# A change to a kernel

A Trainium2 kernel in Tile. Each change is traced through the code before it is run; then its result is given, and at the end why.

## The inputs

From the reference program:

~~~python
D_MODEL = 2048
BATCH = 1
SEQ = 256
DEPTH = 2
N_MIXERS = 2
ATT_GROUPS = ((128, 1), (512, 4), (2048, 16))
N_GROUPS = len(ATT_GROUPS)
HEAD_DIM = 128
HEADS_PER_GROUP = D_MODEL // HEAD_DIM
ATT_WIDTH = HEADS_PER_GROUP * HEAD_DIM
A_IN_COLS = 3 * N_GROUPS * ATT_WIDTH + ATT_WIDTH
BLOCK = 128
N_BUCKETS = 32
MAX_DISTANCE = 2048
CONV_WIDTH = 31
CONV_CH = D_MODEL
B_IN_COLS = 3 * CONV_CH
EPS = 1e-6
N_A = (DEPTH + 1) // 2
N_B = DEPTH // 2
kernel_name = "hybrid_dilated_attn_conformer_conv"
_drawn_inputs = setup_inputs
def setup_inputs(seed: int = 0) -> dict:
    key = jax.random.key(seed)
    ks = jax.random.split(key, 16)
    f32 = jnp.float32
    nrm = lambda k, shape, scale: jax.random.normal(k, shape, f32) * scale
    return {
        "x": nrm(ks[0], (BATCH, SEQ, D_MODEL), 1.0),
        "norm_g": 1.0 + nrm(ks[1], (DEPTH, D_MODEL), 0.02),
        "rel_bias": nrm(ks[2], (N_BUCKETS, N_GROUPS * HEADS_PER_GROUP), 0.3),
        "a_w_in": nrm(ks[3], (N_A, D_MODEL, A_IN_COLS), D_MODEL ** -0.5),
        "a_q_gain": 1.0 + nrm(ks[4], (N_A, N_GROUPS, HEAD_DIM), 0.02),
        "a_k_gain": 1.0 + nrm(ks[5], (N_A, N_GROUPS, HEAD_DIM), 0.02),
        "a_w_out": nrm(ks[6], (N_A, ATT_WIDTH, D_MODEL), ATT_WIDTH ** -0.5),
        "b_w_in": nrm(ks[7], (N_B, D_MODEL, B_IN_COLS), D_MODEL ** -0.5),
        "b_b_in": nrm(ks[8], (N_B, B_IN_COLS), 0.02),
        "b_conv_w": nrm(ks[9], (N_B, CONV_WIDTH, CONV_CH), CONV_WIDTH ** -0.5),
        "b_conv_b": nrm(ks[10], (N_B, CONV_CH), 0.02),
        "b_ln_g": 1.0 + nrm(ks[11], (N_B, CONV_CH), 0.02),
        "b_ln_b": nrm(ks[12], (N_B, CONV_CH), 0.02),
        "b_w_out": nrm(ks[13], (N_B, CONV_CH, D_MODEL), CONV_CH ** -0.5),
        "b_b_out": nrm(ks[14], (N_B, D_MODEL), 0.02),
    }
def setup_inputs(seed=0):
    import zlib
    import numpy as np
    out = dict(_drawn_inputs(seed))
    spreads = {}
    factors = {'norm_g': 4.993,
     'a_q_gain': 8.0,
     'a_k_gain': 8.0,
     'b_b_in': 5.621,
     'b_conv_b': 11.226,
     'b_ln_g': 28.649,
     'b_ln_b': 28.76,
     'b_b_out': 23.864}
    for name, (base, spread) in spreads.items():
        noise = np.random.default_rng([zlib.crc32(name.encode()), seed]).standard_normal(out[name].shape)
        drawn = base * np.exp(spread * noise) if base else spread * noise
        out[name] = __import__('jax').numpy.asarray(drawn.astype(out[name].dtype))
    for name, factor in factors.items():
        out[name] = (out[name] * factor).astype(out[name].dtype)
    return out
~~~

## The kernel

This version passes the check below. Parts that the changes do not touch are left out, as marked.

~~~python
import math
from contextlib import ExitStack
import numpy as np
import concourse.bass as bass
import concourse.tile as tile
from concourse import mybir
from concourse.masks import make_identity
from concourse._compat import with_exitstack
F32 = mybir.dt.float32
F32R = mybir.dt.float32r
AF = mybir.ActivationFunctionType
ALU = mybir.AluOpType
AX = mybir.AxisListType
P = 128
D = 2048
S = 256
KT = D // P
NH = 16
NG = 3
DILATION = (1, 4, 16)
WINDOW = (128, 512, 2048)
NSET = 8
CG = 5
TAPS = 31
EPS = 1e-6
NEG = -1.0e30
N_BUCKETS = 32
MAX_DISTANCE = 2048
V_G0, V_G1, V_QG, V_KG, V_BIN = 0, 16, 32, 35, 38
V_CB, V_LG, V_LB, V_BO, V_CW = 86, 102, 118, 134, 150
V_N = V_CW + KT * TAPS
# ... lines 32 to 38 stand in the diff
    bpool = ctx.enter_context(tc.tile_pool(name="bpool", bufs=1))
    dram = ctx.enter_context(tc.tile_pool(name="dram", bufs=1, space=bass.MemoryType.DRAM))
    psum = ctx.enter_context(tc.tile_pool(name="psum", bufs=1, space=bass.MemoryType.PSUM))
# ... lines 42 to 51 stand in the diff
    N_ALL = N_VI + 2 * KT
    LEAD = 3
# ... lines 54 to 76 stand in the diff
        return nc.vector if n % 3 == 1 else nc.gpsimd
    staged = {}
    def new_chunk(n):
        raw = wpool.tile([P, 1024], F32, tag="raw", name=f"raw{n}")
        hi = wpool.tile([P, 1024], F32R, tag="hi", name=f"hi{n}")
        lo = wpool.tile([P, 1024], F32R, tag="lo", name=f"lo{n}")
        staged[n] = hi, lo
        return raw, hi, lo
    def stage(n):
        raw, hi, lo = new_chunk(n)
        if n < 8:
            xr = load_x(n)
        nc.sync.dma_start(raw, source(n))
        nc.scalar.copy(hi, raw)
        if n < 8:
            split_x(n, xr)
        low_engine(n).tensor_tensor(lo, raw, hi.bitcast(F32), op=ALU.subtract)
    vec = cpool.tile([P, V_N], F32, name="vec")
    ident = cpool.tile([P, P], F32, name="ident")
    ones = cpool.tile([P, 1], F32, name="ones")
    nhalf = cpool.tile([P, 4], F32, name="nhalf")
    nc.gpsimd.memset(ones, 1.0)
    nc.gpsimd.memset(nhalf, -0.5)
    def rsqrt_mean(dst, src, count, n):
        nc.gpsimd.tensor_scalar(dst, src, 1.0 / count, EPS, op0=ALU.mult, op1=ALU.add)
        nc.gpsimd.tensor_tensor(dst, dst, nhalf[:, :n], op=ALU.pow)
    xh = bpool.tile([P, KT, S], F32R, tag="xh", name="xh")
    xl = bpool.tile([P, KT, S], F32R, tag="xl", name="xl")
    mixed = {}
    def open_mixed():
        mixed["h"] = bpool.tile([P, NH, S], F32R, tag="yh", name="yh")
        mixed["l"] = bpool.tile([P, NH, S], F32R, tag="yl", name="yl")
    ph1 = ExitStack()
    apool = ph1.enter_context(tc.tile_pool(name="apool", bufs=1))
# ... lines 111 to 114 left out
    def x_split(k, xr):
        g0 = vec[:, V_G0 + k:V_G0 + k + 1]
        nc.scalar.activation(xh[:, k, :], xr, AF.Copy, scale=g0)
        nc.vector.scalar_tensor_tensor(xl[:, k, :], xr, g0, xh[:, k, :].bitcast(F32), op0=ALU.mult, op1=ALU.subtract)
    def load_first():
        xr = apool.tile([P, 2, S], F32, tag="sc", name="xr0", bufs=2)
        raw, hi, lo = new_chunk(0)
        for i in range(2):
            sl = slice(i * 512, (i + 1) * 512)
            nc.sync.dma_start(raw[:, sl], source(0)[:, sl])
            nc.scalar.dma_start(xr[:, i:i + 1], x_perm[:, i:i + 1, :])
            if i == 0:
                nc.scalar.dma_start(vec[:, :V_HEAD], vecs[:, :V_HEAD])
        warm_up()
        for i in range(2):
            sl = slice(i * 512, (i + 1) * 512)
            nc.scalar.copy(hi[:, sl], raw[:, sl])
            x_split(i, xr[:, i, :])
            nc.vector.tensor_tensor(lo[:, sl], raw[:, sl], hi[:, sl].bitcast(F32), op=ALU.subtract)
    def load_x(c):
        xr = apool.tile([P, 2, S], F32, tag=("sc", "pr")[c % 2], name=f"xr{c}", bufs=2)
# ... lines 136 to 140 left out
    def load_tokens(i):
        if i == 0:
            mixed["x"] = bpool.tile([P, 4, D // 2], F32, tag="yh", name="x_tok")
        nc.sync.dma_start(mixed["x"][:, i, :], x_tok[i])
    def token_squares(i):
        xt = mixed["x"][:, i, :]
        nc.scalar.activation(xt, xt, AF.Square, accum_out=ssx[:, i % 2, i // 2:i // 2 + 1])
    def warm_up():
        ps = t_tile("ps_warm")
        for i in range(20):
            nc.tensor.transpose(ps[:, (i % 4) * P:(i % 4 + 1) * P], ident, ident)
        e = cpool.tile([P, 4], F32, name="e_warm")
        nc.scalar.activation(e, nhalf, AF.Exp)
    def token_sums(ps, c0, src):
        for b in range(2):
            nc.tensor.matmul(ps[:, c0 + b:c0 + b + 1], lhsT=src[:, b * P:(b + 1) * P], rhs=ones, start=True, stop=True)
# ... lines 157 to 159 left out
    def first_norm():
        mixed.clear()
        st = cpool.tile([P, 2], F32, name="st_r0")
        nc.vector.tensor_tensor(st, ssx[:, :, 0], ssx[:, :, 1], op=ALU.add)
        rsqrt_mean(r0, st, D, 2)
        nc.gpsimd.tensor_scalar(r0h, r0, 0.5, 0.0, op0=ALU.mult, op1=ALU.add)
        nc.vector.scalar_tensor_tensor(gqk, vec[:, V_QG:V_QG + NG], P ** -0.5, vec[:, V_KG:V_KG + NG],
                                       op0=ALU.mult, op1=ALU.mult)
        nc.sync.dma_start(vec[:, V_HEAD:], vecs[:, V_HEAD:])
    btab = dram.tile([NH, 4096], F32, name="btab")
    brow = {}
    def bias_load(f):
        if f == 0:
            brow["rb"] = apool.tile([N_BUCKETS, NG * NH], F32, name="rb")
            nc.sync.dma_start(brow["rb"], rel)
            brow["oh"] = apool.tile([N_BUCKETS, 1024], F32, tag="bt", name="oh", bufs=2)
            brow["row"] = apool.tile([NH, 1024], F32, tag="bt", name="row", bufs=2)
            brow["oh_r"] = apool.tile([N_BUCKETS, 1024], F32R, tag="pp", name="oh_r", bufs=1)
        nc.sync.dma_start(brow["oh"], onehot[:, f * 1024:(f + 1) * 1024])
        nc.sync.dma_start(brow["row"], bass.AP(tensor=maskrow.tensor, offset=maskrow.offset + f * 1024,
                                               ap=[[0, NH], [1, 1024]]))
    def bias_split(f):
        if f == 0:
            brow["hi"] = apool.tile([N_BUCKETS, NG * NH], F32R, name="rb_hi")
            brow["lo"] = apool.tile([N_BUCKETS, NG * NH], F32R, name="rb_lo")
            nc.scalar.copy(brow["hi"], brow["rb"])
            nc.vector.tensor_tensor(brow["lo"], brow["rb"], brow["hi"].bitcast(F32), op=ALU.subtract)
        nc.scalar.copy(brow["oh_r"], brow["oh"])
    def bias_rows(f, half):
        ps = t_tile(f"ps_b{f}_{half}")
        for g, c0, c1 in (((0, 0, 512),), ((1, 0, 256), (2, 256, 512)))[half]:
            for i, part in enumerate(("hi", "lo")):
                nc.tensor.matmul(ps[:NH, c0:c1], lhsT=brow[part][:, g * NH:(g + 1) * NH],
                                 rhs=brow["oh_r"][:, half * 512 + c0:half * 512 + c1], start=i == 0, stop=i == 1)
        row = brow["row"][:, half * 512:(half + 1) * 512]
        nc.vector.tensor_tensor(row, ps[:NH, :], row, op=ALU.add)
# ... lines 196 to 204 left out
    def load_bias(head):
        bt = apool.tile([P, 2, 512], F32, tag="bt", name=f"bt{head}", bufs=2)
        base = btab[:, :]
        for f in range(4):
            src = bass.AP(tensor=base.tensor, offset=base.offset + head * 4096 + f * 1024,
# ... lines 210 to 214 left out
    def project(n):
        hi, lo = staged.pop(n)
        cg, kc = divmod(n, 8)
        if kc == 0:
            acc_a[cg] = [acc_tile(f"acc{cg}_{b}") for b in range(2)]
        acc = acc_a[cg]
        order = [(b, p) for b in range(2) for p in range(3)]
        if n < 8:
            order.sort(key=lambda x: x[1])
        for i in range(2):
            k = kc * 2 + i
            wh, wl = hi[:, i * 512:(i + 1) * 512], lo[:, i * 512:(i + 1) * 512]
            for b, p in order:
                sl = slice(b * P, (b + 1) * P)
# ... lines 229 to 237 left out
    def qk_sums(hs, g):
        acc = acc_a[hs * CG + g]
        for b in range(2):
            n = f"{hs}_{g}_{b}"
            sq = apool.tile([P, 4, P], F32, tag="sq", name=f"sq{n}", bufs=2)
# ... lines 243 to 249 left out
    def qk_norm(hs, g):
        acc = acc_a.pop(hs * CG + g)
# ... lines 252 to 256 left out
    def qk_turn(hs, g, b):
        ps = t_tile(f"psq{hs}_{g}_{b}").rearrange("p (c d) -> p c d", c=4)
# ... lines 259 to 262 left out
    def qk_split(hs, g, b):
# ... lines 264 to 266 left out
        ps = sets[hs].pq.pop((g, b))
        sl = slice(b * P, (b + 1) * P)
        qh, ql, kh, kl = qk[:, 0:2, 0, sl], qk[:, 0:2, 1, sl], qk[:, 2:4, 0, sl], qk[:, 2:4, 1, sl]
        nc.scalar.copy(qh, ps[:, 0:2])
        nc.scalar.activation(kh, ps[:, 2:4], AF.Copy, scale=gqk[:, g:g + 1])
        nc.vector.tensor_tensor(ql, ps[:, 0:2], qh.bitcast(F32), op=ALU.subtract)
        nc.vector.scalar_tensor_tensor(kl, ps[:, 2:4], gqk[:, g:g + 1], kh.bitcast(F32), op0=ALU.mult, op1=ALU.subtract)
    def v_split(hs, part, width):
        acc = acc_a[hs * CG + 3 + part]
        out_ = []
        for b in range(2):
            vh = apool.tile([P, width], F32R, tag=f"vh{part}", name=f"vh{hs}_{part}_{b}", bufs=2)
            vl = apool.tile([P, width], F32R, tag=f"vl{part}", name=f"vl{hs}_{part}_{b}", bufs=2)
            nc.scalar.activation(vh, acc[b][:, :width], AF.Copy, scale=r0[:, b:b + 1])
            nc.vector.scalar_tensor_tensor(vl, acc[b][:, :width], r0[:, b:b + 1], vh.bitcast(F32),
                                           op0=ALU.mult, op1=ALU.subtract)
            out_.append((vh, vl))
        if part == 0:
            sets[hs].v01 = out_
        else:
            sets[hs].v2 = out_
    def z_take(hs):
        acc = acc_a.pop(hs * CG + 4)
        sets[hs].zs = []
        for b in range(2):
            zs = apool.tile([P, S], F32, tag="zs", name=f"zs{hs}_{b}", bufs=2)
            nc.scalar.activation(zs, acc[b][:, 256:512], AF.Copy, scale=r0h[:, b:b + 1])
            sets[hs].zs.append(zs)
    def z_gate(hs, b):
        zs = sets[hs].zs[b]
        e = apool.tile([P, S], F32, tag="e", name=f"e{hs}_{b}", bufs=2)
        nc.scalar.activation(e, zs, AF.Tanh)
        nc.vector.scalar_tensor_tensor(zs, e, 1.0, zs, op0=ALU.add, op1=ALU.mult)
    class Unit:
        pass
    def scores(u):
        sl = slice(u.b * P, (u.b + 1) * P)
        u.ps = bank("s", f"s{u.n}", 1)
        u.py = t_tile(f"sy{u.n}").rearrange("p (g c k) -> p g c k", g=2, c=2)
        q, k = u.set.qk[0][:, u.h], u.set.qk[0][:, 2 + u.h]
        for n, (i, j) in enumerate(((0, 0), (0, 1), (1, 0))):
            nc.tensor.matmul(u.ps[:, :S], lhsT=q[:, i, sl], rhs=k[:, j, :], start=n == 0, stop=n == 2)
        for g in range(2):
            q, k = u.set.qk[1 + g][:, u.h], u.set.qk[1 + g][:, 2 + u.h]
            nc.tensor.matmul(u.py[:, g], lhsT=q[:, 0, sl], rhs=k[:, :, sl], start=True, stop=False, skip_group_check=True)
            nc.tensor.matmul(u.py[:, g, 0, :], lhsT=q[:, 1, sl], rhs=k[:, 0, sl], start=False, stop=True,
                             skip_group_check=True)
    def softmax(u):
        sc = apool.tile([P, 512], F32, tag="sc", name=f"sc{u.n}", bufs=2)
        u.m = apool.tile([P, 4], F32, tag="m", name=f"m{u.n}", bufs=4)
        bias = biases[u.head][:, u.b, :].rearrange("p (s i) -> p s i", s=8)[:, :, ::-1]
        s8 = sc.rearrange("p (s i) -> p s i", s=8)
        s4 = sc[:, S:].rearrange("p (g k) -> p g k", g=2)
        nc.vector.tensor_tensor(s8[:, 0:4], u.ps[:, :S].rearrange("p (s i) -> p s i", s=4), bias[:, 0:4], op=ALU.add)
        nc.vector.tensor_tensor(s8[:, 4:8].rearrange("p (g s) i -> p g s i", g=2),
                                u.py[:, :, 0, :].rearrange("p g (s i) -> p g s i", s=2),
                                bias[:, 4:8].rearrange("p (g s) i -> p g s i", g=2), op=ALU.add)
        nc.vector.tensor_tensor(s4, s4, u.py[:, :, 1, :], op=ALU.add)
        nc.vector.tensor_reduce(u.m[:, 1:2], sc, op=ALU.max, axis=AX.X, negate=True)
        u.pr = apool.tile([P, 4, P], F32, tag="pr", name=f"pr{u.n}", bufs=2)
        nc.scalar.activation(u.pr.rearrange("p a b -> p (a b)"), sc, AF.Exp, bias=u.m[:, 1:2], accum_out=u.m[:, 2:3])
    def weigh(u):
        nc.vector.reciprocal(u.m[:, 3:4], u.m[:, 2:3])
        zs = u.set.zs[u.b][:, u.h * P:(u.h + 1) * P]
        nc.vector.tensor_scalar(zs, zs, u.m[:, 3:4], None, op0=ALU.mult)
    def turn(u):
        u.pt = t_tile(f"pt{u.n}").rearrange("p (c q) -> p c q", c=4)
        for c in range(4):
            nc.tensor.transpose(u.pt[:, c, :], u.pr[:, c, :], ident)
    def split(u):
        if u.b == 0:
            u.set.pp[u.h] = apool.tile([P, 4, 4, P], F32R, tag="pp", name=f"pp{u.n}", bufs=1)
        pp = u.set.pp[u.h]
        hi, lo = pp[:, :, 1 + u.b, :], pp[:, :, 3 * u.b, :]
        nc.scalar.copy(hi, u.pt)
        nc.vector.tensor_tensor(lo, u.pt, hi.bitcast(F32), op=ALU.subtract)
    def values(st, h):
        pp, v01, v2 = st.pp.pop(h), st.v01, st.v2
        st.po = bank("o", f"o{st.hs}_{h}", 1)
        po = st.po
        cs = slice(h * P, (h + 1) * P)
        for i in range(2):
            vh, vl = v01[i]
            nc.tensor.matmul(po, lhsT=vh[:, cs], rhs=pp[:, i, :, :], start=i == 0, stop=False, skip_group_check=True)
            nc.tensor.matmul(po[:, P:3 * P], lhsT=vl[:, cs], rhs=pp[:, i, 1:3, :], start=False, stop=False,
                             skip_group_check=True)
        for b in range(2):
            q0 = (1 + b) * P
            for i, ((vh, vl), col) in enumerate(((v01[b], 2 + h), (v2[b], h))):
                cs = slice(col * P, (col + 1) * P)
                nc.tensor.matmul(po[:, 2 * b * P:2 * (b + 1) * P], lhsT=vh[:, cs], rhs=pp[:, 2 + i, 2 * b:2 * b + 2, :],
                                 start=False, stop=False, skip_group_check=True)
                nc.tensor.matmul(po[:, q0:q0 + P], lhsT=vl[:, cs], rhs=pp[:, 2 + i, 1 + b, :],
                                 start=False, stop=i == 1, skip_group_check=True)
    def gated(st, h):
        po = st.po.rearrange("p (c q) -> p c q", c=4)
        xs = apool.tile([P, 2, P], F32, tag="xs", name=f"xs{st.hs}_{h}", bufs=1)
        st.y = apool.tile([P, 2, P], F32, tag="y", name=f"y{st.hs}_{h}", bufs=2)
        nc.scalar.copy(xs, po[:, 0:4:3, :])
        nc.vector.tensor_tensor(st.y, po[:, 1:3, :], xs, op=ALU.add)
        nc.vector.tensor_tensor(st.y, st.y, st.gz.pop(h), op=ALU.mult)
    def y_split(st, h):
        head = 2 * st.hs + h
        src = st.y.rearrange("p b (f i) -> p (b f) i", f=2)
        if not mixed:
            open_mixed()
        hi = mixed["h"][:, head, :].rearrange("p (i f) -> p f i", f=4)
        lo = mixed["l"][:, head, :].rearrange("p (i f) -> p f i", f=4)
        nc.scalar.copy(hi, src)
        nc.vector.tensor_tensor(lo, src, hi.bitcast(F32), op=ALU.subtract)
    def z_turn(st, h):
        st.pz[h] = t_tile(f"pz{st.hs}_{h}")
        for b in range(2):
            nc.tensor.transpose(st.pz[h][:, b * P:(b + 1) * P], st.zs[b][:, h * P:(h + 1) * P], ident)
    def z_put(st, h):
        st.gz[h] = apool.tile([P, 2, P], F32, tag="gz", name=f"gz{st.hs}_{h}", bufs=2)
        nc.scalar.copy(st.gz[h].rearrange("p b q -> p (b q)"), st.pz.pop(h)[:, :2 * P])
    for hs in range(NSET):
        n0 = hs * CG * 8
        last = hs == NSET - 1
        for h in range(2):
            at(n0 + 34 + 2 * h, load_bias, 2 * hs + h)
        for g in range(NG):
            e = n0 + g * 8 + 7
            if e == 7:
                at(e + 4, first_norm)
                e += 4
            at(e + 1, qk_sums, hs, g)
            at(e + 3, qk_norm, hs, g)
            late = 2 * (hs > 0 and g == 0)
            at(e + late + 4, qk_turn, hs, g, 0)
            at(e + late + 5, qk_split, hs, g, 0)
            at(e + 3 * late // 2 + 5, qk_turn, hs, g, 1)
            at(e + 3 * late // 2 + 6, qk_split, hs, g, 1)
        at(n0 + 32, v_split, hs, 0, 512)
        e = n0 + 39
        at(e + 1 - last, v_split, hs, 1, 256)
        at(e + 1 - last, z_take, hs)
        at(e + 2 + last, z_gate, hs, 0)
        at(e + 3 + 2 * last, z_gate, hs, 1)
        for i in range(4):
            u = Unit()
            u.set, u.h, u.b, u.head, u.n = sets[hs], i // 2, i % 2, 2 * hs + i // 2, f"{hs}_{i}"
            t = e + 1 + 2 * i if last else e + 3 + 3 * i
            for dt, fn in ((0, scores), (1, softmax), (2, weigh), (3, turn), (4, split)):
                at(t + dt, fn, u)
            if u.b == 1:
                at(t + 5, values, sets[hs], u.h)
                if last and u.h == 0:
                    t += 2
                at(t + 4, z_turn, sets[hs], u.h)
                at(t + 5, z_put, sets[hs], u.h)
# ... lines 419 to 548 stand in the diff
        before = [i for i, x in enumerate(line) if x[0] == ("merge", j - 2)]
        first = (("first", j), 0.0, conv_first, (j, u, cw, c))
        if before:
            line.insert(before[0] + 1, first)
        else:
            conv_first(j, u, cw, c)
        for t in range(2, TAPS):
# ... lines 556 to 563 stand in the diff
        nc.vector.scalar_tensor_tensor(c[t % 2], u[:, t:t + S], vec[:, cw + t:cw + t + 1], c[t % 2],
                                       op0=ALU.mult, op1=ALU.add)
    def conv_merge(j, c):
        half = f.pool.tile([P, S], F32, tag="half", name=f"half{j}", bufs=2)
        if j <= HALF_J:
            nc.scalar.copy(half, c[1])
        else:
# ... lines 571 to 619 stand in the diff
        nc.vector.tensor_tensor(vv, st[:, :2], st[:, :2], op=ALU.mult)
        nc.vector.tensor_tensor(vv, st[:, 2:4], vv, op=ALU.subtract)
        f.rn = f.pool.tile([P, 4], F32, name="rn")
        rsqrt_mean(f.rn[:, :2], vv, 1, 2)
# ... lines 624 to 642 stand in the diff
    def norm_silu(q):
        for i in range(2):
            j = 2 * q + i
            nc.scalar.activation(f.nq[q][:, i, :], f.nq[q][:, i, :], AF.Silu, scale=vec[:, V_LG + j:V_LG + j + 1],
                                 bias=vec[:, V_LB + j:V_LB + j + 1])
    def norm_gate(q):
        js = slice(2 * q, 2 * q + 2)
        nc.vector.tensor_tensor(f.nq[q], f.nq[q], f.gate[:, js, :], op=ALU.mult)
    def norm_high(q):
        js = slice(2 * q, 2 * q + 2)
        nc.scalar.copy(f.bh[:, js, :], f.nq[q])
# ... lines 654 to 697 stand in the diff
        stage(n)
    for n in range(N_ALL):
        f.n = n
        if n + LEAD < N_ALL:
            stage(n + LEAD)
        if n < N_A:
            project(n)
        elif n < N_WO:
            project_out(n, N_A, mixed["h"], mixed["l"], "wo")
        elif n < N_VI:
            project_b(n)
        else:
            project_out(n, N_VI, f.bh, f.bl, "vo")
# ... lines 711 to 717 stand in the diff
    ratio = np.log(d / np.float32(half)).astype(np.float32) / np.float32(math.log(MAX_DISTANCE / half))
    large = half + (ratio * np.float32(N_BUCKETS - half)).astype(np.int32)
    return np.where(dist < half, dist, np.minimum(large, N_BUCKETS - 1))
def _bias_constants():
    onehot = np.zeros((N_BUCKETS, 4, 8, 128), np.float32)
    mask = np.full((4, 8, 128), NEG, np.float32)
    for f in range(4):
        for s in range(8):
            g = 0 if s < 4 else 1 if s < 6 else 2
            fk = s if s < 4 else 2 * (f // 2) + s % 2
            dil, win = DILATION[g], WINDOW[g]
            for j in range(127):
                dist = 4 * (j - 63) + f - fk
                if dist >= 0 and dist % dil == 0 and dist <= win:
# ... lines 732 to 743 stand in the diff
    from concourse.bass_utils import run_bass_kernel_spmd as _run
    a = {k: np.asarray(v) for k, v in inputs.items()}
    x = a["x"][0]
# ... lines 747 to 753 stand in the diff
        cols(a["norm_g"][0]), cols(a["norm_g"][1]), a["a_q_gain"][0].T, a["a_k_gain"][0].T,
        cols(a["b_b_in"][0]), cols(a["b_conv_b"][0]), cols(a["b_ln_g"][0]), cols(a["b_ln_b"][0]),
        cols(a["b_b_out"][0]),
        a["b_conv_w"][0].reshape(TAPS, KT, P).transpose(2, 1, 0).reshape(P, KT * TAPS)], axis=1)
    arrays["rel"] = a["rel_bias"]
    arrays["onehot"], arrays["maskrow"] = _bias_constants()
    w = a["a_w_in"][0].reshape(D, 10, NSET, 2 * P)
    order = [0, 1, 3, 4, 6, 7, 2, 5, 8, 9]
    w = np.stack([w[:, o] for o in order], axis=2)
# ... lines 763 to 778 stand in the diff
~~~

## The check

Each version is built for the chip and then run in the instruction-level simulator with its race detector on. The run must end, and the outputs must be finite and agree with the reference within bounds. A version can fail by a data race, a semaphore race, a deadlock, NaN or inf, wrong values, a read of memory that it has not written, or a refusal by the build. The simulator fills memory that was never written with NaN and refuses most reads of bytes that still belong to an earlier tile. Tile gives a tile its slot at its first write; tiles of one tag take their slots in the order in which the code first writes them, while other ready work may be reordered; a deadlock over slots is found when the kernel is built.

## Change 1, to the kernel above

~~~diff
--- before.py
+++ after.py
@@ -32,7 +32,7 @@
 V_HEAD = V_BIN
 @with_exitstack
 def hybrid_kernel(ctx: ExitStack, tc: tile.TileContext, x_perm, x_tok, x_nat, vecs, rel, onehot, maskrow,
-                  w_in, w_out, v_in, v_out, out):
+                  w_in, w_out, v_in, v_out, b_out, out):
     nc = tc.nc
     cpool = ctx.enter_context(tc.tile_pool(name="cpool", bufs=1))
     wpool = ctx.enter_context(tc.tile_pool(name="wpool", bufs=5))
@@ -42,10 +42,16 @@
     ctx.enter_context(tc.manual_schedule())
     def bank(tag, name, bufs):
         return psum.tile([P, 512], F32, tag=tag, name=name, bufs=bufs)
+    turns = {"acc": 0, "t": 0}
+    ring = [0, 1, 2, 3]
     def acc_tile(name):
-        return bank("acc", name, 4)
-    def t_tile(name):
-        return bank("t", name, 2)
+        turns["acc"] += 1
+        return bank(f"acc{ring[turns['acc'] % len(ring)]}", name, 1)
+    def t_tile(name, i=None):
+        if i is None:
+            turns["t"] += 1
+            i = turns["t"] % 2
+        return bank(f"t{i}", name, 1)
     N_A = NSET * CG * 8
     N_WO = N_A + 2 * KT
     N_VI = N_WO + 6 * KT
@@ -54,23 +60,18 @@
     steps = {}
     def at(n, fn, *args):
         steps.setdefault(n, []).append((fn, args))
-    units, z_next = [], 0
-    for j in range(KT):
-        units += [2 * j, 2 * j + 1]
-        if j % 2 and j > 2:
-            units.append(32 + z_next)
-            z_next += 1
-    units += [32 + j for j in range(z_next, KT)]
+    NGLU = 8
+    NB = 12
     def source(n):
         if n < N_A:
             return w_in[n]
         if n < N_WO:
             return w_out[n - N_A]
         if n < N_VI:
-            return v_in[2 * units[(n - N_WO) // 2] + (n - N_WO) % 2]
+            return v_in[n - N_WO]
         return v_out[n - N_VI]
     def low_engine(n):
-        if n < N_WO + 8:
+        if n < N_WO + 12:
             return nc.gpsimd if N_A + 3 <= n < N_A + 16 else nc.vector
         if n < N_VI - 3:
             return nc.gpsimd
@@ -419,130 +420,155 @@
                 at(t + 6 - (last and u.h == 0), gated, sets[hs], u.h)
                 at(t + 7 - (last and u.h == 0), y_split, sets[hs], u.h)
     oacc = {}
+    def three(acc, xh_, xl_, wh, wl, first, last):
+        nc.tensor.matmul(acc, lhsT=xh_, rhs=wh, start=first, stop=False)
+        nc.tensor.matmul(acc, lhsT=xl_, rhs=wh, start=False, stop=False)
+        nc.tensor.matmul(acc, lhsT=xh_, rhs=wl, start=False, stop=last)
+    def pair(accs, hi, lo, kc, mh, ml, blocks_first):
+        order = [(i, b) for i in range(2) for b in range(2)]
+        if blocks_first:
+            order.sort(key=lambda x: x[1])
+        for i, b in order:
+            k, cs, ts = 2 * kc + i, slice(i * 512, (i + 1) * 512), slice(b * P, (b + 1) * P)
+            three(accs[b], mh[:, k, ts], ml[:, k, ts], hi[:, cs], lo[:, cs], k == 0, k == KT - 1)
     def project_out(n, n0, mh, ml, tag):
         hi, lo = staged.pop(n)
         m = n - n0
         if m < KT:
             if m == 0:
-                oacc["w"] = [acc_tile(f"{tag}w{i}") for i in range(4)]
-            for ct in range(8):
-                acc = oacc["w"][ct // 2][:, (ct % 2) * S:(ct % 2 + 1) * S]
-                wh, wl = hi[:, ct * P:(ct + 1) * P], lo[:, ct * P:(ct + 1) * P]
-                nc.tensor.matmul(acc, lhsT=wh, rhs=mh[:, m, :], start=m == 0 and ct % 2 == 0, stop=False,
-                                 skip_group_check=True)
-                nc.tensor.matmul(acc, lhsT=wh, rhs=ml[:, m, :], start=False, stop=False, skip_group_check=True)
-                nc.tensor.matmul(acc, lhsT=wl, rhs=mh[:, m, :], start=False, stop=m == KT - 1, skip_group_check=True)
-                oacc[ct] = acc
-        else:
-            ct, half = 8 + (m - KT) // 2, m % 2
-            if half == 0:
-                oacc[ct] = acc_tile(f"{tag}{ct}")[:, :S]
-            products(oacc[ct], hi, lo, half, mh, ml)
-    def products(acc, hi, lo, half, mh, ml):
-        for i in range(8):
-            k = half * 8 + i
-            wh, wl = hi[:, i * P:(i + 1) * P], lo[:, i * P:(i + 1) * P]
-            nc.tensor.matmul(acc, lhsT=wh, rhs=mh[:, k, :], start=k == 0, stop=False)
-            nc.tensor.matmul(acc, lhsT=wh, rhs=ml[:, k, :], start=False, stop=False)
-            nc.tensor.matmul(acc, lhsT=wl, rhs=mh[:, k, :], start=False, stop=k == KT - 1)
+                for cg in range(2):
+                    oacc[cg] = [acc_tile(f"{tag}{cg}_{b}") for b in range(2)]
+            for cg in range(2):
+                cs = slice(cg * 512, (cg + 1) * 512)
+                for b in range(2):
+                    ts = slice(b * P, (b + 1) * P)
+                    three(oacc[cg][b], mh[:, m, ts], ml[:, m, ts], hi[:, cs], lo[:, cs], m == 0, m == KT - 1)
+            return
+        cg, kc = divmod(m, 8)
+        if kc == 0:
+            oacc[cg] = [acc_tile(f"{tag}{cg}_{b}") for b in range(2)]
+        pair(oacc[cg], hi, lo, kc, mh, ml, kc == 7)
     f = Set()
     def load_residual():
-        f.x1 = bpool.tile([P, KT, S], F32, tag="xh", name="x1")
+        f.x1 = bpool.tile([P, 2, D], F32, tag="xh", name="x1")
         for q in range(4):
-            at(N_A + 1 + 2 * q, nc.sync.dma_start, f.x1[:, q * 4:(q + 1) * 4, :], x_nat[:, q * 4:(q + 1) * 4, :])
+            sl = slice(q * 512, (q + 1) * 512)
+            at(N_A + 1 + 2 * q, nc.sync.dma_start, f.x1[:, :, sl], x_nat[:, :, sl])
     def open_second():
         ph1.close()
         f.pool = ctx.enter_context(tc.tile_pool(name="fpool", bufs=1))
         f.hh = f.pool.tile([P, KT, S], F32R, name="hh")
         f.hl = f.pool.tile([P, KT, S], F32R, name="hl")
-        f.gate = f.pool.tile([P, KT, S], F32, name="gate")
+        f.bo = f.pool.tile([P, 2 * D], F32, tag="gate", name="bo")
         f.d = bpool.tile([P, KT, S], F32, tag="xl", name="d")
-        f.ss1 = f.pool.tile([P, S], F32, name="ss1")
-        f.r1 = f.pool.tile([P, S], F32, name="r1")
+        f.ss1 = f.pool.tile([P, 2, 4], F32, name="ss1")
         f.mu = f.pool.tile([P, S], F32, name="mu")
-        f.usum = f.pool.tile([P, S], F32, name="usum")
-        f.dsum = f.pool.tile([P, S], F32, name="dsum")
-        f.qsum = f.pool.tile([P, S], F32, name="qsum")
-    def residual(ct):
-        nc.vector.tensor_tensor(f.x1[:, ct, :], oacc.pop(ct), f.x1[:, ct, :], op=ALU.add)
-    def square_sum(ct):
-        if ct == 0:
-            nc.scalar.activation(f.ss1, f.x1[:, ct, :], AF.Square)
-            return
-        sq = f.pool.tile([P, S], F32, tag="sq1", name=f"sq1_{ct}", bufs=2)
-        nc.scalar.activation(sq, f.x1[:, ct, :], AF.Square)
-        (nc.vector if ct == KT - 1 else nc.gpsimd).tensor_tensor(f.ss1, f.ss1, sq, op=ALU.add)
-    def h_split(ct):
-        g1 = vec[:, V_G1 + ct:V_G1 + ct + 1]
-        nc.scalar.activation(f.hh[:, ct, :], f.x1[:, ct, :], AF.Copy, scale=g1)
-        nc.vector.scalar_tensor_tensor(f.hl[:, ct, :], f.x1[:, ct, :], g1, f.hh[:, ct, :].bitcast(F32),
-                                       op0=ALU.mult, op1=ALU.subtract)
+        f.sb = f.pool.tile([P, 512], F32, name="sb")
+    def residual(cg):
+        for b in range(2):
+            xs = f.x1[:, b, cg * 512:(cg + 1) * 512]
+            nc.vector.tensor_tensor(xs, oacc[cg][b], xs, op=ALU.add)
+        oacc.pop(cg)
+    def square_sum(cg):
+        for b in range(2):
+            sq = f.pool.tile([P, 512], F32, tag="ev", name=f"sq1_{cg}_{b}", bufs=4)
+            nc.scalar.activation(sq, f.x1[:, b, cg * 512:(cg + 1) * 512], AF.Square, accum_out=f.ss1[:, b, cg:cg + 1])
+    def x_turn(q):
+        f.pt[q] = t_tile(f"px{q}").rearrange("p (c t) -> p c t", c=2)
+        for c in range(2):
+            for b in range(2):
+                ct = 2 * q + c
+                nc.tensor.transpose(f.pt[q][:, c, b * P:(b + 1) * P], f.x1[:, b, ct * P:(ct + 1) * P], ident)
+    def h_split(q):
+        ps = f.pt.pop(q)
+        for c in range(2):
+            ct = 2 * q + c
+            g1 = vec[:, V_G1 + ct:V_G1 + ct + 1]
+            nc.scalar.activation(f.hh[:, ct, :], ps[:, c], AF.Copy, scale=g1)
+            nc.vector.scalar_tensor_tensor(f.hl[:, ct, :], ps[:, c], g1, f.hh[:, ct, :].bitcast(F32),
+                                           op0=ALU.mult, op1=ALU.subtract)
+    f.pt = {}
     at(N_A, load_residual)
     at(N_A + 14, open_second)
-    for ct in range(KT):
-        if ct < 8:
-            at(N_A + KT - 1, residual, ct)
-            at(N_A + KT + ct // 2, h_split, ct)
-            at(N_A + KT + ct // 2, square_sum, ct)
-        else:
-            e = N_A + KT + 2 * (ct - 8) + 1
-            at(e, residual, ct)
-            at(e, h_split, ct)
-            at(e, square_sum, ct)
+    for cg, e in enumerate((N_A + 15, N_A + 15, N_A + 23, N_A + 31)):
+        at(e, residual, cg)
+        e += 2 * (cg == 1)
+        at(e + 1, square_sum, cg)
+        for i in range(2):
+            at(e + 1 + i, x_turn, 2 * cg + i)
+            at(e + 2 + i, h_split, 2 * cg + i)
     def spread(ps, c0, col):
         for b in range(2):
             nc.tensor.matmul(ps[:, c0 + b * P:c0 + (b + 1) * P], lhsT=col[:, b:b + 1].to_broadcast([P, P]), rhs=ident,
                              start=True, stop=True)
     def r1_sums():
-        f.ps = acc_tile("ps_r1")
-        token_sums(f.ps, 0, f.ss1)
         st = f.pool.tile([P, 2], F32, name="st_r1")
-        nc.vector.tensor_copy(st, f.ps[:, :2])
-        f.rc = f.pool.tile([P, 2], F32, name="rc_r1")
-        rsqrt_mean(f.rc, st, D, 2)
-    def r1_spread():
-        spread(f.ps, S, f.rc)
-        nc.scalar.copy(f.r1, f.ps[:, S:2 * S])
-    at(N_WO, r1_sums)
-    at(N_WO + 1, r1_spread)
-    acc_b = {}
+        nc.vector.tensor_reduce(st, f.ss1, op=ALU.add, axis=AX.X)
+        f.r1 = f.pool.tile([P, 2], F32, name="r1")
+        rsqrt_mean(f.r1, st, D, 2)
+    def bias_fetch():
+        nc.sync.dma_start(f.bo[:, :D], bass.AP(tensor=b_out.tensor, offset=b_out.offset, ap=[[0, P], [1, D]]))
+    def bias_add(b):
+        nc.vector.tensor_tensor(f.x1[:, b, :], f.x1[:, b, :], f.bo[:, :D], op=ALU.add)
+        if b == 1:
+            f.gate = f.pool.tile([P, KT, S], F32, tag="gate", name="gate")
+    at(N_WO + 1, r1_sums)
+    at(N_WO - 4, bias_fetch)
+    at(N_WO + 4, bias_add, 0)
+    at(N_WO + 6, bias_add, 1)
+    acc_b, ev_b, ps_g = {}, {}, {}
     def project_b(n):
         hi, lo = staged.pop(n)
-        i, half = divmod(n - N_WO, 2)
-        if half == 0:
-            acc_b[units[i]] = acc_tile(f"b{units[i]}")[:, :S]
-        products(acc_b[units[i]], hi, lo, half, f.hh, f.hl)
+        g, kc = divmod(n - N_WO, 8)
+        if kc == 0:
+            if g == 0:
+                ring[:] = [i for i in ring if i != 3]
+                open_convolution()
+            acc_b[g] = [acc_tile(f"b{g}_{b}") for b in range(2)]
+        pair(acc_b[g], hi, lo, kc, f.hh, f.hl, kc in (0, 7))
+    def open_convolution():
+        f.sums = bank("acc3", "sums", 1)
+        f.u = []
+        for i in range(2):
+            u = bpool.tile([P, 8, TAPS - 1 + S], F32, tag=("yh", "yl")[i], name=f"u{i}")
+            nc.gpsimd.memset(u[:, :, :TAPS - 1], 0.0)
+            f.u += [u[:, j, :] for j in range(8)]
+    def take_group(g):
+        accs = acc_b.pop(g)
+        ev_b[g] = []
+        for b in range(2):
+            ev = f.pool.tile([P, 512], F32, tag="ev", name=f"ev{g}_{b}", bufs=4)
+            nc.scalar.activation(ev, accs[b], AF.Copy, scale=f.r1[:, b:b + 1])
+            ev_b[g].append(ev)
+    def turn_group(g, part, t):
+        ps = ps_g[g, part] = t_tile(f"pg{g}_{part}", t).rearrange("p (c t) -> p c t", c=2)
+        for c in range(2):
+            for b in range(2):
+                ct = 2 * part + c
+                nc.tensor.transpose(ps[:, c, b * P:(b + 1) * P], ev_b[g][b][:, ct * P:(ct + 1) * P], ident)
     line = []
     HALF_J = 6
+    CHUNK = 2.72
     clock = [0.0]
     def busy(us):
         clock[0] += us
     def run_line(now):
         clock[0] = max(clock[0], now)
-        while line and clock[0] < now + 2.64:
+        while line and clock[0] < now + CHUNK:
             cost, fn, args = line.pop(0)[1:]
             fn(*args)
             busy(cost)
-    def glu_gate(j):
-        f.tg = f.pool.tile([P, S], F32, tag="tg", name=f"tg{j}", bufs=2)
-        nc.vector.tensor_tensor(f.tg, acc_b.pop(2 * j + 1), f.r1, op=ALU.mult)
-        bg = V_BIN + 16 + j
-        nc.scalar.activation(f.tg, f.tg, AF.Sigmoid, bias=vec[:, bg:bg + 1])
-        busy(0.34)
-    def glu_value(j):
-        f.ta = acc_b.pop(2 * j)
-        nc.vector.tensor_tensor(f.ta, f.ta, f.r1, op=ALU.mult)
-        busy(0.34)
-    def glu(j):
-        u = f.pool.tile([P, TAPS - 1 + S], F32, tag="u", name=f"u{j}", bufs=3)
-        nc.gpsimd.memset(u[:, :TAPS - 1], 0.0)
-        nc.vector.scalar_tensor_tensor(u[:, TAPS - 1:], f.ta, vec[:, V_BIN + j:V_BIN + j + 1], f.tg,
-                                       op0=ALU.add, op1=ALU.mult)
-        busy(0.4)
-        if j == 0:
-            conv_line(j, u)
-        else:
-            at(f.n + 1, conv_line, j, u)
+    def glu(g):
+        pa, pg = ps_g.pop((g, 0)), ps_g.pop((g, 1))
+        ev_b.pop(g)
+        for c in range(2):
+            j = 2 * g + c
+            tg = f.pool.tile([P, S], F32, tag="tg", name=f"tg{j}", bufs=2)
+            nc.scalar.activation(tg, pg[:, c], AF.Sigmoid, bias=vec[:, V_BIN + 16 + j:V_BIN + 17 + j])
+            nc.vector.scalar_tensor_tensor(f.u[j][:, TAPS - 1:], pa[:, c], vec[:, V_BIN + j:V_BIN + j + 1], tg,
+                                           op0=ALU.add, op1=ALU.mult)
+            busy(0.4)
+            at(f.n + 1, conv_line, j, f.u[j])
     def conv_line(j, u):
         c = []
         cw = V_CW + j * TAPS
@@ -556,8 +582,8 @@
             line.append((("tap", j), 0.4, conv_tap, (u, cw, c, t)))
         line.append((("merge", j), 0.7, conv_merge, (j, c)))
     def conv_first(j, u, cw, c):
-        tags = (("s", "o"), ("t", "t"))[j % 2]
-        c += [bank(tags[i], f"c{j}_{i}", 2 if tags[i] == "t" else 1)[:, :S] for i in range(2)]
+        ps = bank(("s", "o")[j % 2], f"c{j}", 1)
+        c += [ps[:, :S], ps[:, S:]]
         nc.scalar.activation(c[0], u[:, 0:S], AF.Identity, scale=vec[:, cw:cw + 1], bias=vec[:, V_CB + j:V_CB + j + 1])
         nc.scalar.activation(c[1], u[:, 1:1 + S], AF.Copy, scale=vec[:, cw + 1:cw + 2])
     def conv_tap(u, cw, c, t):
@@ -571,49 +597,57 @@
             nc.vector.tensor_tensor(half, c[1], f.mu, op=ALU.subtract)
         nc.vector.tensor_tensor(f.d[:, j, :], c[0], half, op=ALU.add)
         if j == 0:
-            nc.gpsimd.tensor_copy(f.usum, f.d[:, 0, :])
+            nc.scalar.copy(f.sums[:, S:], f.d[:, 0, :])
         elif j < HALF_J:
-            nc.gpsimd.tensor_tensor(f.usum, f.usum, f.d[:, j, :], op=ALU.add)
+            nc.vector.tensor_tensor(f.sums[:, S:], f.sums[:, S:], f.d[:, j, :], op=ALU.add)
+            busy(0.36)
             if j == HALF_J - 1:
-                at(f.n + 2, mid_sums)
-                at(f.n + 4, mid_spread)
+                nc.scalar.copy(f.sb[:, :S], f.sums[:, S:])
+                n = f.n + 2
+                while (n - N_WO) % 8 not in (3, 4):
+                    n += 1
+                at(n, mid_sums)
+                at(n + 2, mid_spread)
         elif j == HALF_J:
             nc.vector.tensor_tensor(f.d[:, :j + 1, :], f.d[:, :j + 1, :], f.mu[:, None, :].to_broadcast([P, j + 1, S]),
                                     op=ALU.subtract)
             busy(2.2)
-            at(f.n + 1, gather, 0)
-            at(f.n + 2, gather, j)
-            for i in range(1, j):
-                at(f.n + 2 + 4 * i, gather, i)
+            for i in (0, j, *range(1, j)):
+                squares(i)
         else:
-            gather(j)
-            if j == KT - 1:
-                at(f.n + 1, ln_sums)
+            squares(j)
     def mid_sums():
-        f.ps = acc_tile("ps_mid")
-        token_sums(f.ps, 0, f.usum)
+        f.ps = t_tile("ps_mid", 0)
+        token_sums(f.ps, 0, f.sb[:, :S])
         f.mc = f.pool.tile([P, 2], F32, name="mc")
         nc.vector.tensor_scalar(f.mc, f.ps[:, :2], 1.0 / (HALF_J * P), None, op0=ALU.mult)
     def mid_spread():
         spread(f.ps, S, f.mc)
         nc.scalar.copy(f.mu, f.ps[:, S:2 * S])
-    def gather(j):
+    def squares(j):
         d = f.d[:, j, :]
-        eng = nc.vector if j == KT - 1 else nc.gpsimd
         if j == 0:
-            nc.scalar.activation(f.qsum, d, AF.Square)
+            nc.scalar.activation(f.sums[:, :S], d, AF.Square)
             return
         sq = f.pool.tile([P, S], F32, tag="sq1", name=f"lsq{j}", bufs=2)
         nc.scalar.activation(sq, d, AF.Square)
-        eng.tensor_tensor(f.qsum, f.qsum, sq, op=ALU.add)
         if j == HALF_J:
-            nc.gpsimd.tensor_copy(f.dsum, d)
-        elif j > HALF_J:
-            eng.tensor_tensor(f.dsum, f.dsum, d, op=ALU.add)
+            nc.scalar.copy(f.sums[:, S:], d)
+        before = [i for i, x in enumerate(line) if x[0][0] == "sum"]
+        place = before[-1] + 2 if before else 3
+        line.insert(min(place, len(line)), (("sum", j), 0.75 if j > HALF_J else 0.4, gather, (j, sq)))
+    def gather(j, sq):
+        out_ = f.sb if j == KT - 1 else f.sums
+        if j > HALF_J:
+            nc.vector.tensor_tensor(out_[:, S:], f.sums[:, S:], f.d[:, j, :], op=ALU.add)
+        nc.vector.tensor_tensor(out_[:, :S], f.sums[:, :S], sq, op=ALU.add)
+        if j == KT - 1:
+            ring[:] = [0, 1, 2, 3]
+            at(f.n + 1, ln_sums)
     def ln_sums():
-        f.ps = acc_tile("ps_ln")
-        token_sums(f.ps, 0, f.dsum)
-        token_sums(f.ps, 2, f.qsum)
+        f.ps = t_tile("ps_ln", 0)
+        token_sums(f.ps, 0, f.sb[:, S:])
+        token_sums(f.ps, 2, f.sb[:, :S])
         st = f.pool.tile([P, 4], F32, name="st_ln")
         nc.vector.tensor_scalar(st, f.ps[:, :4], 1.0 / D, None, op0=ALU.mult)
         vv = f.pool.tile([P, 2], F32, name="vv")
@@ -624,19 +658,19 @@
         nc.vector.scalar_tensor_tensor(f.rn[:, 2:4], st[:, :2], -1.0, f.rn[:, :2], op0=ALU.mult, op1=ALU.mult)
         at(f.n + 1, ln_spread)
     def ln_spread():
-        f.rnb = t_tile("ps_rn").rearrange("p (a b) -> p a b", a=2)
+        f.rnb = t_tile("ps_rn", 0).rearrange("p (a b) -> p a b", a=2)
         spread(f.rnb[:, 0, :], 0, f.rn[:, 0:2])
         spread(f.rnb[:, 1, :], 0, f.rn[:, 2:4])
         f.bh = bpool.tile([P, KT, S], F32R, tag="yh", name="bh")
         f.bl = bpool.tile([P, KT, S], F32R, tag="yl", name="bl")
         f.nq = {}
         for q in range(KT // 2):
-            t = max(f.n + 1 + q, N_VI + 2 * q - 8)
-            for dt, fn in enumerate((norm, norm_silu, norm_gate, norm_high, norm_low)):
+            t = max(f.n + 1 + 3 * q // 2, N_VI + 2 * q - 6)
+            for dt, fn in ((0, norm), (0, norm_silu), (1, norm_gate), (1, norm_high), (2, norm_low)):
                 at(t + dt, fn, q)
     def norm(q):
         js = slice(2 * q, 2 * q + 2)
-        uq = f.nq[q] = bank(("s", "o", "t")[q % 3], f"nq{q}", 1 if q % 3 < 2 else 2).rearrange("p (a b) -> p a b", a=2)
+        uq = f.nq[q] = bank(("s", "o")[q % 2], f"nq{q}", 1).rearrange("p (a b) -> p a b", a=2)
         for i in range(2):
             nc.vector.tensor_tensor((f.d[:, js, :], uq)[i], f.d[:, js, :], f.rnb[:, i:i + 1, :].to_broadcast([P, 2, S]),
                                     op=(ALU.mult, ALU.add)[i])
@@ -654,44 +688,33 @@
     def norm_low(q):
         js = slice(2 * q, 2 * q + 2)
         nc.vector.tensor_tensor(f.bl[:, js, :], f.nq.pop(q), f.bh[:, js, :].bitcast(F32), op=ALU.subtract)
-    def z_scale(j):
-        nc.vector.tensor_tensor(f.gate[:, j, :], acc_b.pop(32 + j), f.r1, op=ALU.mult)
-        busy(0.34)
-    def z_silu(j):
-        nc.scalar.activation(f.gate[:, j, :], f.gate[:, j, :], AF.Silu, bias=vec[:, V_BIN + 32 + j:V_BIN + 33 + j])
-    def add_bias(j):
-        nc.scalar.activation(f.x1[:, j, :], f.x1[:, j, :], AF.Identity, bias=vec[:, V_BO + j:V_BO + j + 1])
-    glu_end = 0
-    for i, un in enumerate(units):
-        e = N_WO + 2 * i + 1
-        if un >= 32:
-            at(e + (i < len(units) - 1), z_scale, un - 32)
-        elif un % 2 == 0:
-            at(e + 1, glu_value, un // 2)
+    def z_silu(g, part):
+        ps = ps_g.pop((g, part))
+        for c in range(2):
+            j = 4 * (g - NGLU) + 2 * part + c
+            nc.scalar.activation(f.gate[:, j, :], ps[:, c], AF.Silu, bias=vec[:, V_BIN + 32 + j:V_BIN + 33 + j])
+    for g in range(NB):
+        e = N_WO + 8 * g + 7
+        at(e, take_group, g)
+        if g < NGLU:
+            at(e + 1, turn_group, g, 1, 1)
+            at(e + 1, turn_group, g, 0, 0)
+            at(e + 2, glu, g)
         else:
-            late = 0 if un == 1 else 1
-            at(e + late, glu_gate, un // 2)
-            at(e + late + 1, glu, un // 2)
-            glu_end = e + late + 1
-    for i, un in enumerate(units):
-        e = N_WO + 2 * i + 1
-        if un >= 32:
-            j = un - 32
-            at(max(e + 2, glu_end + 2 + j // 2), z_silu, j)
-    for j in range(KT):
-        at(N_WO + 12 + 3 * j, add_bias, j)
-    def store(ct):
-        o = f.pool.tile([P, S], F32, tag="ob", name=f"ob{ct}", bufs=8)
-        nc.vector.tensor_tensor(o, oacc.pop(ct), f.x1[:, ct, :], op=ALU.add)
-        if ct == KT - 1:
-            nc.sync.dma_start(out[ct], o)
-        else:
-            at(f.n + 1, nc.sync.dma_start, out[ct], o)
-    for ct in range(KT):
-        if ct < 8:
-            at(N_VI + KT - 1, store, ct)
-        else:
-            at(N_VI + KT + 2 * (ct - 8) + 1, store, ct)
+            for part in range(2):
+                at(e + 1 + 2 * part, turn_group, g, part, 1)
+                at(e + 2 + 2 * part, z_silu, g, part)
+    def store(cg):
+        accs = oacc.pop(cg)
+        for b in range(2):
+            o = f.pool.tile([P, 512], F32, tag="ev", name=f"ob{cg}_{b}", bufs=4)
+            for h in range(1 + (cg == 3 and b == 1)):
+                sl = slice(h * S, (h + 1) * S) if cg == 3 and b == 1 else slice(0, 512)
+                c0 = cg * 512
+                nc.vector.tensor_tensor(o[:, sl], accs[b][:, sl], f.x1[:, b, c0 + sl.start:c0 + sl.stop], op=ALU.add)
+                (nc.sync, nc.scalar)[h].dma_start(out[b * P:(b + 1) * P, c0 + sl.start:c0 + sl.stop], o[:, sl])
+    for cg, m in enumerate((15, 15, 23, 31)):
+        at(N_VI + m, store, cg)
     make_identity(nc, ident)
     load_first()
     for n in range(1, LEAD):
@@ -711,7 +734,7 @@
         for fn, args in steps.pop(n, ()):
             fn(*args)
         if N_WO <= n:
-            run_line(2.64 * (n - N_WO))
+            run_line(CHUNK * (n - N_WO))
 def _bucket(dist):
     half = N_BUCKETS // 2
     d = np.maximum(dist, 1).astype(np.float32)
@@ -732,12 +755,11 @@
                     mask[f, s, j] = 0.0
                     onehot[int(_bucket(np.array(dist))), f, s, j] = 1.0
     return onehot.reshape(N_BUCKETS, 4096), mask.reshape(1, 4096)
-def _tiles(w):
-    c = w.shape[1] // P
-    return w.reshape(2, 8, P, c, P).transpose(3, 0, 2, 1, 4).reshape(c, 2, P, 1024)
+def _groups(w):
+    c = w.shape[1]
+    return w.reshape(8, 2, P, c, 512).transpose(3, 0, 2, 1, 4).reshape(c * 8, P, 1024)
 def _out_chunks(w):
-    rows = w[:, :1024].reshape(KT, P, 1024)
-    return np.concatenate([rows, _tiles(w[:, 1024:]).reshape(KT, P, 1024)])
+    return np.concatenate([w[:, :1024].reshape(KT, P, 1024), _groups(w[:, 1024:].reshape(D, 2, 512))])
 def kernel(**inputs):
     import concourse.bacc as _bacc
     import concourse.tile as _tile
@@ -747,7 +769,7 @@
     arrays = {}
     arrays["x_perm"] = x.reshape(64, 4, KT, P).transpose(3, 2, 1, 0).reshape(P, KT, S)
     arrays["x_tok"] = x.reshape(64, 4, D).transpose(1, 0, 2).reshape(2, P, 2, D // 2).transpose(2, 0, 1, 3).reshape(4, P, D // 2)
-    arrays["x_nat"] = x.reshape(S, KT, P).transpose(2, 1, 0)
+    arrays["x_nat"] = x.reshape(2, P, D).transpose(1, 0, 2)
     def cols(v):
         return v.reshape(-1, P).T
     arrays["vecs"] = np.concatenate([
@@ -763,16 +785,17 @@
     w = w.reshape(8, 2, P, NSET, CG, 512).transpose(3, 4, 0, 2, 1, 5)
     arrays["w_in"] = w.reshape(NSET * CG * 8, P, 1024)
     arrays["w_out"] = _out_chunks(a["a_w_out"][0])
-    vi = a["b_w_in"][0].reshape(D, 3, KT, P)
-    ag = vi[:, :2].transpose(0, 2, 1, 3).reshape(D, 2 * D)
-    arrays["v_in"] = _tiles(np.concatenate([ag, vi[:, 2].reshape(D, D)], axis=1)).reshape(96, P, 1024)
+    vi = a["b_w_in"][0].reshape(D, 3, 8, 2 * P)
+    ag = vi[:, :2].transpose(0, 2, 1, 3).reshape(D, 8, 512)
+    arrays["v_in"] = _groups(np.concatenate([ag, vi[:, 2].reshape(D, 4, 512)], axis=1))
     arrays["v_out"] = _out_chunks(a["b_w_out"][0])
+    arrays["b_out"] = a["b_b_out"]
     arrays = {k: np.ascontiguousarray(v) for k, v in arrays.items()}
     nc = _bacc.Bacc("TRN2", target_bir_lowering=False, num_devices=1)
     args = [nc.dram_tensor(k, v.shape, mybir.dt.from_np(v.dtype), kind="ExternalInput").ap() for k, v in arrays.items()]
-    args.append(nc.dram_tensor("out_t", (KT, P, S), F32, kind="ExternalOutput").ap())
+    args.append(nc.dram_tensor("out_t", (S, D), F32, kind="ExternalOutput").ap())
     with _tile.TileContext(nc) as tc:
         hybrid_kernel(tc, *args)
     r = _run(nc, [arrays], core_ids=[0])
     got = np.asarray(r.results[0]["out_t"])
-    return np.ascontiguousarray(got.reshape(D, S).T)[None]
+    return got[None]
~~~

### Trace

1. Hunks in order.
   - Signature: gains `b_out`.
   - Banks: `acc` with 4 bufs becomes `acc0..acc3` through `ring`; `t` with 2 bufs becomes `t0`, `t1`.
   - `units` is dropped, `v_in` is read in plain order, and `low_engine` moves its bound.
   - Output projections: now token-major, `[128 tokens, 512 columns]`, one bank per token block.
   - Residual: `x1` is `[P, 2, D]`, tag `xh`. `bo` shares tag `gate`. `ss1` and `r1` shrink. `x_turn` transposes through `t`.
   - `project_b`: 12 groups of 8 chunks. `sums` takes `acc3`, and `u` takes tags `yh`/`yl`.
   - `ev` (4 bufs), `turn_group` and `glu` per group; `CHUNK` is 2.72.
   - Convolution: both halves share one bank, `s` or `o`.
   - Merge and sums: `mid_sums` moves to a chosen step; `gather` becomes line entries.
   - Norm, silu and store timings; host layouts; output shape `(S, D)`.

2. PSUM count: `acc0..3`, `t0`, `t1`, `s`, `o` are eight banks of 2 KiB, the whole of PSUM per partition. It fits exactly.

3. Can fixed alternation of `t` deadlock in the first phase? Each new t tile needs the one two before it released. Steps relative to a period: scores at 2, 5, 8, 11; turns at 5, 8, 11, 14; z turns at 9 and 15; the next set's `qk_turn` at 13 and 15. At 9, `split` of pt1 is listed before `z_turn`, which takes pt1's bank. At 14, pt3 takes py3's bank, read at 12. At 15, `z_turn` takes the bank that `qk_split` freed at 14, and `qk_turn` takes pt3's bank after its `split` in the same step. For the last set, step 48 takes py3's bank, read at 47. The printed steps have no cycle; the bias callers are left out.

4. `acc` ring: the first phase makes 80 tiles, `wo` turns 81 to 88, with tags 1,2,3,0,1,2,3,0. Group 0 of `project_b` takes turns 89 and 90, modulo 3: acc2 and acc0, whose residuals were read at N_A+23 and N_A+31. `sums` on acc3 is first written at merge 0, after `wo3_0` was read. Closed by `residual` at `N_A + 31`.

5. Weight layouts. `_groups` gives row `kc*256 + i*128 + p`, matching `k = 2 * kc + i`. Groups 0 to 7 hold 256 value columns and 256 gate columns, matching `part` 0 and 1. z uses `4 * (g - NGLU) + 2 * part + c`. Shapes and indices agree.

6. Is `hh` written before `project_b` reads it? The last `x_turn` steps are N_WO and N_WO+1, with splits at N_WO+1 and N_WO+2, and channels 12 to 15 are read at kc=6, N_WO+6. `bias_add` at N_WO+4 follows the last transpose and `r1_sums`. `bo` is only half filled, and only `[:, :D]` is read. In order.

7. `u` reuses `yh`/`yl` at N_WO, after the last `wo` matmuls. The memset fills the 30 leading columns and `glu` the other 256 before `conv_line`. `conv_first(j)` comes after merge j-2 on its bank, through `line.insert(before[0] + 1, first)`.

8. `mid_sums` on t0. The chosen step has residue 3 or 4, the spread 5 or 6; t0 is next opened at residue 0 and was read by `glu` at residue 1. The bank is safe. The new wait delays the write of `f.mu`, though, so does `f.mu` still exist before merge 6?

9. The line by hand, with r = n - N_WO. `glu(0)` is at r=9 and `conv_line` for 0 and 1 at r=10, so the clock starts at 27.2. One channel is 29 taps of 0.4 = 11.6, then a merge of 0.7, plus 0.36 for j = 1 to 5. Each `glu` adds 0.8, at r = 17, 25, 33, 41. Lines for the next pair arrive at r = 18, 26, 34, before the line runs dry.
   - merge 0 starts at 38.8, ends at 39.5.
   - merge 1 starts at 51.9, ends at 52.96.
   - merge 2 ends at 65.62; merge 3 starts at 78.02, ends at 79.08.
   - merge 4 starts at 91.48, ends at 92.54.
   - merge 5 starts at 104.14. 104.14 / 2.72 = 38.3, so it is emitted in r=38.

10. In merge 5, `n = f.n + 2` gives r=40, residue 0. `while (n - N_WO) % 8 not in (3, 4)` walks to 43. So `mid_sums` is at r=43 and `at(n + 2, mid_spread)` at r=45.

11. Merge 6 follows merge 5 directly: its taps were appended at r=34, and no `sum` entry exists yet. It starts at 104.14 + 1.06 + 11.6 + 0.8 = 117.6, and 117.6 / 2.72 = 43.2. It is emitted in r=43 by `run_line`, after that chunk's steps. There the `elif j == HALF_J` branch issues `nc.vector.tensor_tensor(f.d[:, :j + 1, :], ..., f.mu[:, None, :]...)`.

12. Who writes `f.mu` earlier? `open_second` only makes the tile. The single writer is `nc.scalar.copy(f.mu, f.ps[:, S:2 * S])` in `mid_spread`, two chunks later in code. Tile can order only against an earlier writer, and there is none: the subtraction reads bytes no instruction has written to this tile. The old timing, +2 and +4 from merge 5, fell inside the 4.9 chunks between the merges; the new +7 does not. An error of a tap or two in the clock does not change this, since the gap is about 1.8 chunks.

13. Later places, briefly. The line ends near r=90, so norms start ahead of `vo`. z silu for q=7 at N_VI+3 precedes its gate product. `rnb` holds t0 while z turns use t1 only. `ob` tiles take `ev` slots after the last turns at N_VI+2. Nothing further is found.

14. Forecast: the certain fault is the read of `f.mu` at merge 6 before its first write, fixed by the emission order on every schedule. It should be met as a read of unwritten memory; NaN in `d` would be its consequence if it were let through.

Verdict before the run: it reads memory that it has not written, or goes out of bounds (chance of passing: 7 in 100).

### Result

The version read memory that it had not written, or went out of bounds.

~~~text
RuntimeError: Attempt to read data for sbuf tensor mu_8868 (id: 1543) accessed memory that's potentially conflicting with
  - qk7_1_7989 (line 266, id: 1391)
  - qk7_2_8174 (line 266, id: 1424)
~~~

## Trying a fix

Steps 8 to 12 found it. `mu_8868` is `f.mu`, read at merge 6 in r=43 before `mid_spread` writes it in r=45; `qk7_1` and `qk7_2` are earlier tiles whose bytes it overlaps. The spread must come sooner, without touching t0 before `glu` has read it.

~~~diff
--- before.py
+++ after.py
@@ -605,8 +605,8 @@
                 nc.scalar.copy(f.sb[:, :S], f.sums[:, S:])
                 n = f.n + 2
-                while (n - N_WO) % 8 not in (3, 4):
+                while (n - N_WO) % 8 not in (1, 2, 3, 4):
                     n += 1
                 at(n, mid_sums)
-                at(n + 2, mid_spread)
+                at(n + 1, mid_spread)
         elif j == HALF_J:
             nc.vector.tensor_tensor(f.d[:, :j + 1, :], f.d[:, :j + 1, :], f.mu[:, None, :].to_broadcast([P, j + 1, S]),
~~~

The walk from r=40 stops at 41, so `mid_spread` runs in r=42, before merge 6 in r=43. In r=41 `glu` is listed before `mid_sums`, so t0 is read before it is reopened, and the next turn on t0 is at r=48. Clock and bank order stay as built. What remains is a fault in the later convolution sums or norms that the early stop hid; none shows in the printed lines. Chance of passing: 79 in 100.

The patched version passed the check.

The pass confirms that `mid_spread` one step after `mid_sums`, now in r=42, writes `f.mu` before merge 6 reads it; no later fault showed in the check, and the patched version was not run on a chip. It cures the fault. It gives up the two steps between `glu`'s read of t0 and its reopening: both now fall in r=41. The wider residues and the shorter spread were not tested separately.

## Why change 1 failed

Tile orders a read only against writers issued before it in the code, so a deferred write has to be issued ahead of its first reader. The rule that bytes of an earlier tile may not be read comes from the check. Before the change, the spread came four chunks after merge 5, inside the distance to merge 6.

A chip would be harmed, by the code: the mean subtracted at merge 6 would be stale bytes, by the message likely query/key data, giving wrong numbers (not run).

The trace in hindsight. The forecast was right about the fault and its kind. Steps 9 to 12 decided it, and their numbers hold on recount. Step 6 is off in one place: only channels 12 and 13 are read at kc=6, while 14 and 15 are read at kc=7, N_WO+7; its order still holds. Step 14's NaN would likely not have followed: the bytes were refused as another tile's, and by the message they belong to query/key tiles, so a read let through would likely give wrong finite values. Step 3 rested partly on left-out bias callers; that the kernel builds and the patched version passes settles that doubt about slots. The patched version also keeps the rings, layouts and `u` reuse that steps 4 to 7 closed.

To carry over. When a change moves a deferred write to a computed later step, work out that step in numbers and compare it with the step at which the first reader is issued, above all where the reader runs from a separate time-driven queue.
